# A change to a kernel

A Trainium2 kernel in Tile for eight cores. Each change is traced through the code before it is run; then its result is given, and at the end why.

## The inputs

From the reference program:

~~~python
D_MODEL = 1024
BATCH = 1
SEQ = 512
DEPTH = 2
CHUNK = 64
LEFT_CHUNKS = 8
BAND = LEFT_CHUNKS + 1
N_HEADS = 16
HEAD_DIM = D_MODEL // N_HEADS
D_ATT = N_HEADS * HEAD_DIM
REL_CLIP = 128
N_REL = 2 * REL_CLIP + 1
D_RNN = ((4 * D_MODEL // 3 + 127) // 128) * 128
RNN_BLOCKS = 16
RNN_BLOCK_DIM = D_RNN // RNN_BLOCKS
CONV_WIDTH = 4
LRU_C = 8.0
D_FF = ((8 * D_MODEL // 3 + 127) // 128) * 128
EPS = 1e-6
IN_SPLITS = (D_RNN, 2 * D_RNN, 2 * D_RNN + D_ATT, 2 * D_RNN + 2 * D_ATT,
             2 * D_RNN + 3 * D_ATT, 2 * D_RNN + 3 * D_ATT + D_MODEL)
D_IN = 2 * D_RNN + 3 * D_ATT + 2 * D_MODEL
kernel_name = "hybrid_rglru_chunkattn_macaron"
~~~

The reference program's inputs, by name, type and shape, before any split over the cores:

~~~text
x: bfloat16 [1, 512, 1024]
norm_ffn1: bfloat16 [2, 1024]
ffn1_w_gate: bfloat16 [2, 1024, 2816]
ffn1_w_up: bfloat16 [2, 1024, 2816]
ffn1_w_down: bfloat16 [2, 2816, 1024]
norm_mix: bfloat16 [2, 1024]
w_in: bfloat16 [2, 1024, 7936]
gate_bias: bfloat16 [2, 2048]
conv_w: bfloat16 [2, 4, 1408]
conv_b: bfloat16 [2, 1408]
rg_w_a: bfloat16 [2, 16, 88, 88]
rg_b_a: bfloat16 [2, 1408]
rg_w_x: bfloat16 [2, 16, 88, 88]
rg_b_x: bfloat16 [2, 1408]
rg_lambda: bfloat16 [2, 1408]
w_up_a: bfloat16 [2, 1408, 1024]
q_gain: bfloat16 [2, 64]
k_gain: bfloat16 [2, 64]
rel_table: bfloat16 [2, 16, 257]
w_up_b: bfloat16 [2, 1024, 1024]
w_out: bfloat16 [2, 1024, 1024]
norm_ffn2: bfloat16 [2, 1024]
ffn2_w_gate: bfloat16 [2, 1024, 2816]
ffn2_w_up: bfloat16 [2, 1024, 2816]
ffn2_w_down: bfloat16 [2, 2816, 1024]
~~~

## The kernel

This version passes the check below.

~~~python
import contextlib
import concourse.bass as bass
from concourse import mybir
BF = mybir.dt.bfloat16
F32 = mybir.dt.float32
HF = mybir.dt.float16
XS = 0.0625
PRIORITY = {}
ALU = mybir.AluOpType
AF = mybir.ActivationFunctionType
AX = mybir.AxisListType
CORES = ("core_a", "core_b", "hbm")
L = 2
S = 512
H = 256
D = 1024
EPS = 1e-6
FFT = (8, 8, 6)
FFB = (0, 8, 16)
def input_shard_spec():
    last3 = (None, None, CORES)
    last2 = (None, CORES)
    return {
        "ffn1_w_gate": last3, "ffn1_w_up": last3, "ffn1_w_down": last3,
        "ffn2_w_gate": last3, "ffn2_w_up": last3, "ffn2_w_down": last3,
        "norm_mix": last2, "norm_ffn2": last2,
        "conv_w": last3, "conv_b": last2,
        "rg_w_a": (None, CORES, None, None), "rg_w_x": (None, CORES, None, None),
        "rg_b_a": last2, "rg_b_x": last2, "rg_lambda": last2,
        "w_up_a": last3, "w_up_b": last3, "w_out": last3,
        "rel_table": (None, CORES, None),
    }
def kernel(tc, ins, outs):
    nc = tc.nc
    with contextlib.ExitStack() as st:
        Kernel(tc, nc, st, ins, outs[0]).run()
class Kernel:
    def __init__(self, tc, nc, st, ins, out):
        self.tc, self.nc, self.ins, self.out = tc, nc, ins, out
        self.V, self.A, self.G, self.P, self.Y = nc.vector, nc.scalar, nc.gpsimd, nc.tensor, nc.sync
        self.c = st.enter_context(tc.sbuf_pool(name="const", bufs=1))
        self.w = st.enter_context(tc.sbuf_pool(name="work", bufs=2))
        psum = st.enter_context(tc.psum_pool(name="ps", bufs=1))
        self.banks = [(0.0, psum.tile([128, 512], F32, name=f"bank{i}")) for i in range(8)]
        self.tasks, self.loads, self.lastmm = [], [], None
        self.reset_model()
        c = self.c.tile
        self.hx = c([128, 8, S], HF, name="hx")
        self.hn = c([128, 8, S], HF, name="hn")
        self.aall = c([128, 22, S], HF, name="aall")
        self.zall = c([128, 11, S], HF, name="zall")
        self.oall = c([128, 2, 8, H], HF, name="oall")
        self.mall = c([128, 8, S], HF, name="mall")
        self.ssall = c([128, 2, 8, 2], F32, name="ssall")
        self.cc = st.enter_context(tc.collective(
            replica_groups=[list(range(8))],
            shared_outs=[self.hx[:], self.aall[:], self.zall[:], self.oall[:], self.mall[:], self.ssall[:]],
            sems=72,
        ))
        self.nsem = 0
    def spawn(self, gen, cls, hh):
        name = gen.__name__
        self.tasks.append(dict(gen=gen, lab=name, lab2=f"{name}{self.layer[hh]}{hh}", cls=cls, hh=hh, ready=self.t, ev=None, kind="N", n=len(self.tasks)))
    def pri(self, t):
        return PRIORITY.get(t["lab"], 0.0) + PRIORITY.get(t["lab2"], 0.0)
    def fire(self, ev, t=None):
        self.events[ev] = self.t if t is None else t
    def loop(self):
        while self.tasks:
            best = None
            for t in self.tasks:
                if t["ev"] is not None:
                    if t["ev"] not in self.events:
                        continue
                    t["ready"], t["ev"] = max(t["ready"], self.events[t["ev"]]), None
                start = max(t["ready"], self.clk["pe"] - 0.05) if t["kind"] == "P" else t["ready"]
                key = (start + self.pri(t), t["cls"], self.prog[t["hh"]], t["n"])
                if best is None or key < best[0]:
                    best = (key, t)
            if best is None:
                raise RuntimeError(f"waiting for {[t['ev'] for t in self.tasks]}")
            t = best[1]
            key = (max(t["ready"], self.clk["pe"] - 0.05) if t["kind"] == "P" else t["ready"],)
            self.pump(key[0])
            if t["kind"] == "P" and key[0] - self.clk["pe"] > 1.0 and min(x[0] for x in self.banks) < self.clk["pe"]:
                self.t = 0.0
                p = self.bank()
                for _ in range(int((key[0] - self.clk["pe"] - 0.2) * 0.5 / 0.33)):
                    self.columns(384, self.clk["pe"])
                    self.nc.tensor.matmul(p[:, 0:384], self.zero[:, 0:128], self.zero[:], start=True, stop=True)
                self.banks.append((self.clk["pe"], p))
            self.t, self.task = t["ready"], t
            pe0 = self.clk["pe"]
            try:
                r = next(t["gen"])
            except StopIteration:
                self.tasks.remove(t)
                continue
            if self.clk["pe"] > pe0:
                self.prog[t["hh"]] += self.work
                self.work = 0.0
            t["kind"], t["ev"] = r if isinstance(r, tuple) else (r, None)
            t["ready"] = self.t
    def pump(self, now):
        while self.loads and (self.loads[0][3] is None or self.loads[0][3] in self.events):
            if self.clk["dma"] > now + max(self.depth + PRIORITY.get(self.span, 0.0), 0.3) or now < self.lastload + 0.6:
                return
            self.lastload = now
            x = self.loads.pop(0)
            if x[0] == ("mixv", 0):
                self.span = "depth1"
            if x[0] == ("gu", 0, 2):
                self.depth, self.span = 1.5, "depth2"
            if x[0] == ("mixq", 1):
                self.span = "depth3"
            self.clk["dma"] = max(self.clk["dma"], now + 1.5) + x[2]
            x[1](self.lastmm if now > 18.0 else None)
            self.loaded[x[0]] = self.clk["dma"] + 1.5
    def need(self, tag):
        while any(x[0] == tag for x in self.loads):
            x = self.loads.pop(0)
            self.clk["dma"] = max(self.clk["dma"], self.t + 1.5) + x[2]
            x[1](None)
            self.loaded[x[0]] = self.clk["dma"] + 1.5
        self.t = max(self.t, self.loaded.get(tag, 0.0))
    def op(self, eng, dur, t=None):
        start = max(self.clk[eng], (self.t if t is None else t) + 0.13)
        self.clk[eng] = self.t = start + dur
        return self.t
    def bank(self):
        n = min(range(len(self.banks)), key=lambda i: self.banks[i][0])
        t, p = self.banks.pop(n)
        self.t = max(self.t, t)
        return p
    def free(self, p):
        self.banks.append((self.t + 0.1, p))
    def bcast(self, parts, acquire, t=None):
        sem = self.cc.sems[self.nsem]
        self.nsem += 1
        inc = 0
        nbytes = 0
        for out, in_, pat, sizes in parts:
            inc += self.cc.remote_dma_broadcast_einops(out, in_, remote_sem=sem, repeat=pat, sizes=sizes)
            n = 8
            for d in in_.shape:
                n *= d
            nbytes += n * mybir.dt.size(in_.dtype)
        self.cc.wait_inc(sem, inc, acquire=[acquire])
        t = self.t if t is None else t
        self.clk["pool"] = max(self.clk["pool"], t + 0.1) + 0.05 * len(parts)
        self.clk["dma"] = max(self.clk["dma"], self.clk["pool"] + 0.4) + nbytes / 360e3
        return self.clk["dma"] + 0.25
    def mm(self, out, lhsT, rhs, start, stop):
        self.lastmm = self.nc.tensor.matmul(out, lhsT, rhs, start=start, stop=stop)
        self.columns(rhs.shape[-1], self.t)
        return self.lastmm
    def columns(self, n, t):
        start = max(self.clk["pe"], t + 0.1)
        k = int((start + 8.72) / 3.4133)
        busy = self.ticks.get(k - 1, 0) >= 3060
        d = n / (1200 if not busy else 2400 if self.ticks.get(k - 2, 0) < 3060 else 1950)
        self.ticks[k] = self.ticks.get(k, 0) + n
        self.clk["pe"] = start + d
        self.work += d
    def pe_done(self):
        self.t = self.clk["pe"] + 0.06
    @staticmethod
    def free_size(ap):
        n = 1
        for d in ap.shape[1:]:
            n *= d
        return n
    def act(self, out, in_, func, bias=0.0, scale=1.0, accum_out=None, t=None, table=0.0):
        kw = {} if accum_out is None else dict(accum_out=accum_out)
        i = self.lastact = self.nc.scalar.activation(out=out, in_=in_, func=func, bias=bias, scale=scale, **kw)
        ptr = not isinstance(bias, float) or not isinstance(scale, float)
        self.op("act", table + 0.06 + self.free_size(out) * 0.83e-3 + 0.09 * ptr + 0.09 * (accum_out is not None), t)
        return i
    def vcost(self, out, rate, t):
        self.op("dve", 0.065 + self.free_size(out) * 1.05e-3 / rate, t)
    def stt(self, out, in0, scalar, in1, op0, op1, t=None):
        self.vcost(out, 1, t)
        return self.V.scalar_tensor_tensor(out=out, in0=in0, scalar=scalar, in1=in1, op0=op0, op1=op1)
    def tt(self, out, in0, in1, op, rate=1, t=None):
        self.vcost(out, rate, t)
        return self.V.tensor_tensor(out=out, in0=in0, in1=in1, op=op)
    def ts(self, out, in0, scalar1, scalar2, op0, op1=None, rate=2, t=None):
        self.vcost(out, rate, t)
        kw = {} if op1 is None else dict(op1=op1)
        return self.V.tensor_scalar(out=out, in0=in0, scalar1=scalar1, scalar2=scalar2, op0=op0, **kw)
    def cp(self, out, in_, rate=1, t=None):
        self.vcost(out, rate, t)
        return self.V.tensor_copy(out, in_)
    def gtt(self, out, in0, in1, op, t=None):
        self.op("pool", 0.255 + self.free_size(out) * 1.665e-3, t)
        return self.G.tensor_tensor(out=out, in0=in0, in1=in1, op=op)
    def square(self, opt, out, in_, rate):
        opt = PRIORITY.get(opt, 0)
        if opt == 1:
            self.gtt(out, in_, in_, ALU.mult)
        elif opt == 2:
            self.tt(out, in_, in_, ALU.mult, rate=rate)
        else:
            self.act(out, in_, AF.Square)
    def pow(self, out, in_):
        self.op("pool", 0.4 + 0.155 * self.free_size(out))
        return self.G.tensor_tensor(out=out, in0=in_, in1=self.mh[:, 0:self.free_size(out)], op=ALU.pow)
    def reset_model(self):
        self.clk = dict(pe=0.0, dve=0.0, act=0.0, pool=0.0, dma=0.0)
        self.t, self.work, self.lastload = 0.0, 0.0, 0.0
        self.ticks = {}
        self.events, self.loaded = {}, {}
        self.prog = [0.0, 5.0]
        self.layer = [0, 0]
        self.depth, self.span = 3.0, "depth0"
    def setup(self):
        c, ins, Y, A, G, V = self.c.tile, self.ins, self.Y, self.A, self.G, self.V
        xv = ins["x"][0].rearrange("(a p) d -> p a d", p=128)
        self.alloc_weights()
        self.xt = self.spare[:, 0:4096].rearrange("p (a d) -> p a d", a=4)
        wg, wu, wd = self.W[0, 1]
        g8 = c([8, 128], BF, name="g8")
        Y.dma_start(out=g8[:], in_=ins["norm_ffn1"][0].rearrange("(k p) -> k p", p=128))
        A.dma_start(out=self.xt[:, 0], in_=xv[:, 0])
        Y.dma_start(out=self.xt[:, 1], in_=xv[:, 1])
        A.dma_start(out=wg, in_=ins["ffn1_w_gate"][0].rearrange("(k p) c -> p k c", p=128))
        Y.dma_start(out=wu, in_=ins["ffn1_w_up"][0].rearrange("(k p) c -> p k c", p=128))
        Y.dma_start(out=self.xt[:, 2:4], in_=xv[:, 2:4])
        self.nc.scalar.preload_act_table_set("exp_and_others")
        ident = self.ident = c([128, 128], BF, name="ident")
        flip = self.flip = c([128, 128], BF, name="flip")
        for t, base, step in ((ident, 0, -1), (flip, -127, 1)):
            G.memset(t[:], 0.0)
            G.affine_select(out=t[:], in_=t[:], compare_op=ALU.not_equal, fill=1.0, base=base,
                            pattern=[[step, 128]], channel_multiplier=1)
        self.zero = c([128, 384], BF, name="zero")
        V.memset(self.zero[:], 0.0)
        self.ones = c([128, 1], BF, name="ones")
        V.memset(self.ones[:], 1.0)
        self.hsel = c([128, 2], BF, name="hsel")
        V.memset(self.hsel[:], 0.0)
        V.memset(self.hsel[0:64, 0:1], 1.0)
        V.memset(self.hsel[64:128, 1:2], 1.0)
        self.mh = c([128, 8], F32, name="mh")
        V.memset(self.mh[:], -0.5)
        self.r128 = c([32, 128], BF, name="r128")
        V.memset(self.r128[:], 0.0)
        V.memset(self.pad, 0.0)
        self.g0 = c([128, 8], F32, name="g0")
        p = self.bank()
        pb = p[:].bitcast(BF)
        self.P.transpose(pb[:, 0:8], g8[:], ident[0:8, 0:8])
        V.tensor_scalar(out=self.g0[:], in0=pb[:, 0:8], scalar1=XS, scalar2=None, op0=ALU.mult)
        self.free(p)
        self.xbuf = c([88, 2, 3 + S], HF, name="xbuf")
        self.cw = c([88, L, 4, 2, 88], BF, name="cw")
        V.memset(self.xbuf[:, :, 0:3], 0.0)
        self.hr = c([88, 2, S], F32, name="hr")
        self.kT = c([128, S], HF, name="kT")
        self.vt = c([128, 4, 128], HF, name="vt")
        self.xT = c([128, S], F32, name="xT")
        self.xo = c([128, 4, 128], BF, name="xo")
        self.r88 = c([32, 88], BF, name="r88")
        self.rq = c([4, 64], BF, name="rq")
        self.rt = c([4, 257], BF, name="rt")
        self.junk = self.spare2[:, 1024:2048]
    def load_early(self):
        ins, G, r128 = self.ins, self.G, self.r128
        G.dma_start(out=r128[17:19], in_=ins["norm_mix"][:, :])
        G.dma_start(out=r128[19:21], in_=ins["norm_ffn2"][:, :])
        G.dma_start(out=self.rt[:], in_=ins["rel_table"][:, :, :].rearrange("l h n -> (l h) n"))
        rq = self.rq
        G.dma_start(out=rq[0:2], in_=ins["q_gain"][:, :])
        G.dma_start(out=rq[2:4], in_=ins["k_gain"][:, :])
        G.dma_start(out=self.r88[0:16], in_=ins["conv_w"][:, :, :].rearrange("l j (b p) -> (l j b) p", p=88))
        self.pid = self.Y.partition_id()
        self.apid = self.A.partition_id()
    def load_params(self):
        ins, Y, G = self.ins, self.Y, self.G
        r88, r128 = self.r88, self.r128
        pid = self.pid
        Y.dma_start(out=r128[16:17], in_=ins["norm_ffn1"][1:2, bass.ds(pid * 128, 128)])
        Y.dma_start(out=r128[21:25], in_=ins["gate_bias"][:, :].rearrange("l (g d) -> (l g) d", g=2)[:, bass.ds(pid * 128, 128)])
        for n, k in enumerate(("conv_b", "rg_b_a", "rg_b_x", "rg_lambda")):
            (Y if n else G).dma_start(out=r88[16 + 4 * n:20 + 4 * n], in_=ins[k][:, :].rearrange("l (b p) -> (l b) p", p=88))
    def params(self):
        c, V, ident = self.c.tile, self.V, self.ident
        p = self.bank()
        pb = p[:].bitcast(BF)
        for a in range(4):
            self.P.transpose(pb[:, 128 * a:128 * a + 128], self.xo[:, a, :], ident[:])
        self.P.transpose(pb[:88, 512:544], self.r88[:], ident[0:32, 0:32])
        self.P.transpose(pb[:, 544:576], self.r128[:], ident[0:32, 0:32])
        for h in range(2):
            self.P.transpose(pb[64 * h:64 * h + 64, 576:580], self.rq[:], ident[0:4, 0:4])
        V.tensor_copy(self.xT[:], pb[:, 0:512])
        self.p88 = c([88, 32], F32, name="p88")
        V.tensor_copy(self.p88[:], pb[:88, 512:544])
        self.p128 = c([128, 36], F32, name="p128")
        V.tensor_copy(self.p128[:], pb[:, 544:580])
        self.free(p)
        self.gb = c([128, 4], F32, name="gb")
        V.tensor_scalar(out=self.gb[:], in0=self.p128[:, 21:25], scalar1=0.5, scalar2=None, op0=ALU.mult)
        self.qg = c([128, 2], F32, name="qg")
        V.tensor_scalar(out=self.qg[:], in0=self.p128[:, 32:34], scalar1=0.125, scalar2=None, op0=ALU.mult)
        self.rb = c([88, 8], F32, name="rb")
        V.tensor_scalar(out=self.rb[:], in0=self.p88[:, 20:28], scalar1=0.5, scalar2=None, op0=ALU.mult)
    def decays(self):
        c, V = self.c.tile, self.V
        lam = self.p88[:, 28:32]
        t1, t2, t3 = (c([88, 4], F32, name=f"sp{i}") for i in range(3))
        self.c1 = c([88, 4], F32, name="c1")
        self.c2 = c([88, 4], F32, name="c2")
        self.stt(t1[:], lam, -1.0, lam, ALU.mult, ALU.min)
        self.act(t2[:], t1[:], AF.Exp)
        self.act(t3[:], t2[:], AF.Ln, bias=1.0, table=1.3)
        self.op("act", 1.3)
        yield "N"
        V.tensor_scalar(out=t1[:], in0=lam, scalar1=-1.0, scalar2=0.0, op0=ALU.mult, op1=ALU.max)
        V.tensor_tensor(out=t2[:], in0=t1[:], in1=t3[:], op=ALU.add)
        V.tensor_scalar(out=self.c1[:], in0=t2[:], scalar1=-4.0, scalar2=None, op0=ALU.mult)
        V.tensor_scalar(out=self.c2[:], in0=t2[:], scalar1=-8.0, scalar2=None, op0=ALU.mult)
    def setup_bias(self):
        c, V, G = self.c.tile, self.V, self.G
        rt = self.rt
        ext = c([4, 384], BF, name="ext")
        V.tensor_copy(ext[:, 0:128], rt[:, 256:257].to_broadcast([4, 128]))
        V.tensor_copy(ext[:, 128:383], rt[:, 255:0:-1])
        V.memset(ext[:, 383:384], 0.0)
        dram = self.nc.dram_tensor("rel_ext", [4, 384], BF, kind="Internal")
        self.Y.dma_start(out=dram[:, :], in_=ext[:])
        self.rel_ext = dram
    def load_toep(self):
        dram = self.rel_ext
        self.toep = self.spare2[:, 0:1024].rearrange("p (n c) -> p n c", n=4)
        for n in range(4):
            self.Y.dma_start(out=self.toep[:, n, :], in_=bass.AP(tensor=dram, offset=n * 384, ap=[[1, 128], [1, 256]]))
        self.bias = self.c.tile([128, 4, 4, 128], BF, name="bias")
    def bias_tiles(self, n):
        V = self.V
        p = self.bank()
        self.mm(p[:, 0:256], self.flip[:], self.toep[:, n, :], True, True)
        V.tensor_copy(self.bias[:, n, 2:4, :], p[:, 0:256].rearrange("p (a b) -> p a b", a=2))
        V.tensor_copy(self.bias[:, n, 0:2, :], p[:, 0:1].unsqueeze(2).to_broadcast([128, 2, 128]))
        V.memset(self.bias[0:64, n, 3, 64:128], -1e30)
        self.free(p)
    def alloc_weights(self):
        c = self.c.tile
        self.W = {}
        for f in (1, 2):
            gu = c([128, 2, 8, 352], BF, name=f"wgu{f}")
            ws = (gu[:, 0], gu[:, 1], c([128, 22, 128], BF, name=f"wd{f}"))
            self.spare = gu[:].rearrange("p a k c -> p (a k c)")
            self.spare2 = ws[2][:].rearrange("p s c -> p (s c)")
            for l in range(L):
                self.W[l, f] = ws
        mx = dict(
            a=c([128, 8, 2, 120], BF, name="wab"), c=c([128, 8, 128], BF, name="wc"),
            q=c([128, 8, 5, 128], BF, name="wq"),
            ua=c([128, 11, 128], BF, name="ua"), ub=c([128, 8, 128], BF, name="ub"),
            o=c([128, 8, 128], BF, name="wo"),
            ra=c([88, 2, 88], BF, name="ra"), rx=c([88, 2, 88], BF, name="rx"))
        for l in range(L):
            self.W[l, "m"] = mx
        self.pad = mx["a"][:, :, :, 88:96]
    def q(self, tag, out, in_, cost, gate=None):
        def emit(after):
            d = self.Y.dma_start(out=out, in_=in_())
            if after is not None:
                self.tc.add_manual_dep(d.ins, after.ins.name, mybir.DependencyInfo(mybir.DependencyClass.Sync, mybir.DependencyReason.DATA), reason="pace")
        self.loads.append((tag, emit, cost, gate))
    def q_gu(self, l, f, gate=None):
        wg, wu, _ = self.W[l, f]
        for k in (0, 4):
            for w, n in ((wg, "gate"), (wu, "up")):
                self.q(("gu", l, f), w[:, k:k + 4], lambda k=k, n=n: self.ins[f"ffn{f}_w_{n}"][l].rearrange("(k p) c -> p k c", p=128)[:, k:k + 4], 1.1, gate)
    def q_down(self, l, f, gate=None):
        wd = self.W[l, f][2]
        for F, B, t in zip(FFT, FFB, range(3)):
            def src(F=F, t=t):
                v = self.ins[f"ffn{f}_w_down"][l].rearrange("(r c) n -> r c n", c=352)[:, 128 * t:128 * t + 16 * F, :]
                return v.rearrange("r (q f) n -> r q f n", q=16)
            self.q(("down", l, f), wd[:, B:B + F, :], src, 0.75, gate)
    def q_mix(self, l, gate=None):
        w, ins = self.W[l, "m"], self.ins
        wi = lambda: ins["w_in"][l].rearrange("(k p) c -> p k c", p=128)
        col = lambda mul, base, n: (lambda: wi()[:, :, bass.ds(self.pid * mul + base, n)])
        g = f"free:in:{gate}" if gate is not None else None
        for n in range(2):
            self.q(("mixq", l), w["q"][:, :, n, :], col(128, 2816 + 1024 * n, 128), 1.45, g)
        for b in range(2):
            self.q(("mixa", l), w["a"][:, :, b, 0:88], col(176, 88 * b, 88), 1.0, g)
            self.q(("mixa", l), w["a"][:, :, b, 96:120], col(176, 1408 + 88 * b + 64, 24), 0.45, g)
        self.q(("mixv", l), w["q"][:, :, 2, :], col(128, 2816 + 2048, 128), 1.45, g)
        for b in range(2):
            self.q(("mixc", l), w["c"][:, :, 64 * b:64 * b + 64], col(176, 1408 + 88 * b, 64), 0.73, g)
        for n in (3, 4):
            self.q(("mixg", l), w["q"][:, :, n, :], col(128, 2816 + 1024 * n, 128), 1.45, g)
        g = f"free:mix:{gate}" if gate is not None else None
        self.q(("rg", l), w["ra"][:], lambda: ins["rg_w_a"][l].rearrange("b i j -> i b j"), 0.17, g)
        self.q(("rg", l), w["rx"][:], lambda: ins["rg_w_x"][l].rearrange("b i j -> i b j"), 0.17, g)
        for b in range(2):
            self.q(("up", l), w["ua"][64 * b:64 * b + 64],
                   lambda b=b: ins["w_up_a"][l].rearrange("(r b q s) c -> b r q s c", r=8, b=2, q=8)[b], 0.55, g)
        self.q(("up", l), w["ub"][:], lambda: ins["w_up_b"][l].rearrange("(p s) c -> p s c", s=8), 0.8, g)
        self.q(("up", l), w["o"][:], lambda: ins["w_out"][l].rearrange("(p s) c -> p s c", s=8), 0.8, g)
    def start(self, hh):
        xt = self.xt
        ss = self.w.tile([128, 2], F32, name="ss0")
        def squares():
            for j in range(2):
                yield ("N", f"x{2 * hh + j}")
                self.act(self.junk, xt[:, 2 * hh + j], AF.Square, accum_out=ss[:, j:j + 1])
            yield "N"
            yield from self.rnorm(0, 1, hh, ss)
        self.spawn(squares(), 0, hh)
        for a in (2 * hh, 2 * hh + 1):
            yield ("P", f"x{a}")
            p = self.bank()
            pb = p[:].bitcast(BF).rearrange("p (k t) -> p k t", k=8)
            for k in range(8):
                self.P.transpose(pb[:, k, :], xt[:, a, 128 * k:128 * k + 128], self.ident[:])
            self.op("pe", 0.5)
            yield "N"
            self.tt(self.hx[:, :, 128 * a:128 * a + 128], pb, self.g0[:].unsqueeze(2).to_broadcast([128, 8, 128]), ALU.mult)
            self.free(p)
        self.fire(f"hx:0:1:{hh}")
    def rnorm(self, l, f, hh, tot=None):
        key = f"{l}:{f}:{hh}"
        T = slice(H * hh, H * hh + H)
        e = self.w.tile([128, 2], F32, name="e", bufs=4)
        if tot is None:
            yield ("N", f"ss:{key}")
            tot = self.w.tile([128, 2], F32, name="tot")
            self.V.tensor_reduce(out=tot[:], in_=self.ssall[:, hh].rearrange("p r t -> p t r"), op=ALU.add, axis=AX.X)
            self.op("dve", 0.085)
        self.ts(e[:], tot[:], 1.0 / D, EPS, ALU.mult, ALU.add)
        r = self.w.tile([128, 2], HF, name="r")
        self.pow(r[:], e[:])
        self.e[l, f, hh] = e
        yield "P"
        p = self.bank()
        for j in range(2):
            self.mm(p[:, 128 * j:128 * j + 128], r[:, j:j + 1].to_broadcast([128, 128]), self.ident[:], True, True)
        self.pe_done()
        yield "N"
        R = self.R[hh] = self.w.tile([128, H], HF, name=f"R{hh}")
        self.act(R[:], p[:, 0:H], AF.Copy, scale=1.0 / XS)
        self.free(p)
        self.fire(f"R:{key}")
        yield ("N", f"hx:{key}")
        for c in range(4):
            self.tt(self.hn[:, 2 * c:2 * c + 2, T], self.hx[:, 2 * c:2 * c + 2, T],
                    R[:].unsqueeze(1).to_broadcast([128, 2, H]), ALU.mult, rate=2)
            if c == 1:
                ready = self.t + 0.15
        self.fire(f"hn:{key}", ready)
    def gu(self, l, f, hh):
        wg, wu, _ = self.W[l, f]
        key = f"{l}:{f}:{hh}"
        T = slice(H * hh, H * hh + H)
        wt = self.w.tile
        yield ("P", f"hx:{key}")
        self.need(("gu", l, f))
        first = (l, f, hh) == (0, 1, 0)
        for t in range(3):
            F, B = FFT[t], FFB[t]
            m = 16 * F
            raw = t == 0 and not self.soon(f"hn:{key}")
            src = self.hx if raw else self.hn
            if first and t == 1:
                continue
            p = self.bank()
            for i, w in enumerate((wg, wu)):
                if first and t == 0:
                    yield ("P", ("g0", "u0")[i])
                    p1 = p1 if i else self.bank()
                    for k in range(8):
                        self.mm(p[:m, H * i:H * i + H], w[:, k, 0:m], src[:, k, T], k == 0, k == 7)
                    if i:
                        self.pe_done()
                        self.spawn(self.gu_evac(l, f, hh, 0, p, raw), 0, hh)
                    yield "P"
                    for k in range(8):
                        self.mm(p1[:, H * i:H * i + H], w[:, k, m:2 * m], src[:, k, T], k == 0, k == 7)
                    continue
                for k in range(8):
                    self.mm(p[:m, H * i:H * i + H], w[:, k, 128 * t:128 * t + m], src[:, k, T], k == 0, k == 7)
                if i == 0:
                    yield "P"
            self.pe_done()
            if first and t == 0:
                self.spawn(self.gu_evac(l, f, hh, 1, p1, raw), 0, hh)
            else:
                self.spawn(self.gu_evac(l, f, hh, t, p, raw), 0, hh)
            if t == 0:
                yield ("P", f"hn:{key}")
            elif t == 1:
                yield "P"
        if hh == 1:
            self.fire(f"free:gu:{l}:{f}")
    def soon(self, ev):
        return ev in self.events and self.events[ev] < max(self.t, self.clk["pe"]) + 0.2
    def gu_evac(self, l, f, hh, t, p, raw):
        key = f"{l}:{f}:{hh}"
        T = slice(H * hh, H * hh + H)
        wt = self.w.tile
        F, B = FFT[t], FFB[t]
        m = 16 * F
        if raw:
            yield ("N", f"R:{key}")
            g = wt([128, 2, H], F32, name="gr")
            for i in range(2):
                self.tt(g[:m, i], p[:m, H * i:H * i + H], self.R[hh][:m], ALU.mult)
            gate, up = g[:m, 0], g[:m, 1]
        else:
            yield "N"
            gate, up = p[:m, 0:H], p[:m, H:2 * H]
        th = wt([128, H], F32, name="th")
        self.act(th[:m], gate, AF.Tanh, scale=0.5)
        yield "N"
        s = wt([128, H], F32, name="sg")
        self.stt(s[:m], th[:m], 1.0, gate, ALU.add, ALU.mult)
        a = wt([128, H], HF, name="aown", bufs=4)
        self.stt(a[:m], s[:m], 0.125, up, ALU.mult, ALU.mult)
        self.free(p)
        yield "N"
        self.fire(f"a{t}:{key}", self.bcast([(self.aall[:, B:B + F, T], a[:m], "R (q f) t -> S (R q) f t", dict(q=16, f=F))],
                                            self.aall[:, B:B + F, T]))
    def down(self, l, f, hh, nxt):
        wd = self.W[l, f][2]
        key = f"{l}:{f}:{hh}"
        T = slice(H * hh, H * hh + H)
        yield ("P", f"a0:{key}")
        self.need(("down", l, f))
        if nxt is None:
            yield from self.last(l, f, hh)
            return
        p = self.bank()
        for t in range(3):
            if t:
                yield ("P", f"a{t}:{key}")
            for s in range(FFB[t], FFB[t] + FFT[t]):
                self.mm(p[:, 0:H], wd[:, s, :], self.aall[:, s, T], s == 0, s == 21)
        self.pe_done()
        if hh == 1:
            self.fire(f"free:down:{l}:{f}")
        yield "N"
        yield from self.post(hh, p, 2.0, nxt)
    def split_x(self, hh):
        T = slice(H * hh, H * hh + H)
        x = self.xT[:, T]
        hi, lo = (self.w.tile([128, H], BF, name=n) for n in ("xhi", "xlo"))
        self.ts(hi[:], x, 0.5, None, ALU.mult)
        self.stt(lo[:], x, 0.5, hi[:], ALU.mult, ALU.subtract)
        self.s["x", hh] = hi, lo
    def last(self, l, f, hh):
        wd = self.W[l, f][2]
        key = f"{l}:{f}:{hh}"
        ps = [self.bank() for _ in range(2)]
        toks = [slice(H * hh + 128 * j, H * hh + 128 * j + 128) for j in range(2)]
        for j in range(2):
            for n, x in enumerate(self.s["x", hh]):
                self.mm(ps[j][:, 0:128], x[:, 128 * j:128 * j + 128], self.ident[:], n == 0, False)
        for t in range(3):
            if t:
                yield ("P", f"a{t}:{key}")
            for j in range(2):
                for s in range(FFB[t], FFB[t] + FFT[t]):
                    self.mm(ps[j][:, 0:128], self.aall[:, s, toks[j]], wd[:, s, :], False, s == 21)
                if t == 2:
                    self.pe_done()
                    self.spawn(self.store(ps[j], toks[j], hh, j), 0, hh)
                    if j == 0:
                        yield "P"
    def store(self, p, tok, hh, j):
        yield "N"
        xs = self.w.tile([128, 128], BF, name="xs")
        if j:
            self.ts(xs[:], p[:, 0:128], 2.0, None, ALU.mult, rate=1)
        else:
            self.act(xs[:], p[:, 0:128], AF.Copy, scale=2.0)
        self.free(p)
        dst = self.oall[:].bitcast(BF)[:, hh].rearrange("p s t -> p (s t)")[:, 1024 * j:1024 * j + 1024].rearrange("p (r d) -> p r d", r=8)
        self.bcast([(dst, xs[:], "R p d -> S p R d", None)], dst)
        (self.A if j and hh else self.Y).dma_start(out=self.out[0, tok, :], in_=dst.rearrange("p r d -> p (r d)"))
    def post(self, hh, p, scale, nxt):
        l, f, gcol = nxt
        key = f"{l}:{f}:{hh}"
        T = slice(H * hh, H * hh + H)
        x = self.xT[:, T]
        self.stt(x, p[:, 0:H], scale, x, ALU.mult, ALU.add)
        self.free(p)
        t0 = self.t
        xg = self.w.tile([128, H], HF, name="xg")
        self.ts(xg[:], x, self.p128[:, gcol:gcol + 1], XS, ALU.mult, ALU.mult, rate=1.5)
        self.fire(f"hx:{key}", self.bcast([(self.hx[:, :, T], xg[:], "R p t -> S p R t", None)], self.hx[:, :, T]))
        sq = self.w.tile([128, H], BF, name="sq")
        self.act(sq[:], x, AF.Square, t=t0)
        yield "P"
        q = self.bank()
        for j in range(2):
            self.mm(q[:, j:j + 1], sq[:, 128 * j:128 * j + 128], self.ones[:], True, True)
        self.pe_done()
        yield "N"
        ss = self.w.tile([128, 2], F32, name="ss")
        self.cp(ss[:], q[:, 0:2])
        self.free(q)
        self.fire(f"ss:{key}", self.bcast([(self.ssall[:, hh], ss[:], "R p t -> S p R t", None)], self.ssall[:, hh]) + 0.1)
        yield "N"
        if (l, f) == (L - 1, 2):
            self.split_x(hh)
    def mixin(self, l, hh):
        w = self.W[l, "m"]
        key = f"{l}:m:{hh}"
        T = slice(H * hh, H * hh + H)
        s = self.s[l, hh] = {}
        yield ("P", f"hx:{key}")
        self.need(("mixq", l))
        pqk = s["pqk"] = self.bank()
        for n in range(2):
            for k in range(8):
                self.mm(pqk[:, H * n:H * n + H], w["q"][:, k, n, :], self.hx[:, k, T], k == 0, k == 7)
            if n == 0:
                yield "P"
        self.pe_done()
        self.spawn(self.qknorm(l, hh), 0, hh)
        yield "P"
        pab = self.bank()
        self.need(("mixa", l))
        y = s["y"] = self.w.tile([88, 2, H], HF, name="y")
        raw = not self.soon(f"hn:{key}")
        src = self.hx if raw else self.hn
        for b in range(2):
            for k in range(8):
                self.mm(pab[:120, H * b:H * b + H], w["a"][:, k, b, :], src[:, k, T], k == 0, k == 7)
            if b == 0:
                yield "P"
        self.pe_done()
        def evac_ab():
            if not raw:
                yield "N"
                self.act(self.xbuf[:, :, 3 + H * hh:3 + H * hh + H], pab[0:88, :].rearrange("p (b t) -> p b t", b=2), AF.Copy)
                for b in range(2):
                    self.fire(f"xr{b}:{key}")
                yield "N"
                self.act(y[64:88], pab[96:120, :].rearrange("p (b t) -> p b t", b=2), AF.Copy)
                self.free(pab)
                return
            yield ("N", f"R:{key}")
            for b in range(2):
                self.tt(self.xbuf[:, b, 3 + H * hh:3 + H * hh + H], pab[0:88, H * b:H * b + H], self.R[hh][0:88], ALU.mult)
                self.fire(f"xr{b}:{key}")
            yield "N"
            for b in range(2):
                self.tt(y[64:88, b], pab[96:120, H * b:H * b + H], self.R[hh][96:120], ALU.mult)
            self.free(pab)
        self.spawn(evac_ab(), 0, hh)
        yield ("P", f"hn:{key}")
        proj = lambda out, lhs: [self.mm(out, lhs(k), self.hn[:, k, T], k == 0, k == 7) for k in range(8)]
        pv = self.bank()
        self.need(("mixv", l))
        for j in range(2):
            o = pv[:, 128 * j:128 * j + 128]
            for k in range(8):
                self.mm(o, self.hn[:, k, H * hh + 128 * j:H * hh + 128 * j + 128], w["q"][:, k, 2, :], k == 0, k == 7)
        self.pe_done()
        def evac_v():
            self.act(self.vt[:, 2 * hh:2 * hh + 2, :], pv[:, 0:H].rearrange("p (a d) -> p a d", a=2), AF.Copy)
            self.free(pv)
            self.fire(f"v:{key}")
            yield "N"
        self.spawn(evac_v(), 0, hh)
        yield "P"
        pc = self.bank()
        self.need(("mixc", l))
        proj(pc[:, 0:H], lambda k: w["c"][:, k, :])
        self.pe_done()
        def evac_c():
            t0 = self.t
            for b in range(2):
                self.act(y[0:64, b, :], pc[64 * b:64 * b + 64, 0:H], AF.Copy, t=t0)
            self.free(pc)
            self.fire(f"y:{key}")
            yield "N"
        self.spawn(evac_c(), 0, hh)
        yield "P"
        pg = self.bank()
        self.need(("mixg", l))
        for g in range(2):
            proj(pg[:, H * g:H * g + H], lambda k: w["q"][:, k, 3 + g, :])
            if g == 0:
                yield "P"
        self.pe_done()
        if hh == 1:
            self.fire(f"free:in:{l}")
        yield "N"
        gt = s["g"] = self.w.tile([128, 2, H], F32, name="gt")
        t0 = self.t
        for g in range(2):
            self.act(gt[:, g, :], pg[:, H * g:H * g + H], AF.Tanh, bias=self.gb[:, 2 * l + g:2 * l + g + 1], scale=0.5, t=t0)
        self.free(pg)
    def qknorm(self, l, hh):
        s = self.s[l, hh]
        key = f"{l}:m:{hh}"
        T = slice(H * hh, H * hh + H)
        pqk = s["pqk"]
        sq = self.w.tile([128, 2 * H], BF, name="sqqk")
        self.act(sq[:], pqk[:], AF.Square)
        t1 = self.t
        qs = self.w.tile([128, 2 * H], F32, name="qs")
        self.act(qs[:], pqk[:], AF.Copy, t=t1)
        self.free(pqk)
        self.t = t1
        yield "P"
        q8 = self.bank()
        for j in range(4):
            self.mm(q8[:, 2 * j:2 * j + 2], sq[:, 128 * j:128 * j + 128], self.hsel[:], True, True)
        self.pe_done()
        yield ("N", f"R:{key}")
        e2 = self.w.tile([128, 2], F32, name="e2")
        self.ts(e2[:], self.e[l, "m", hh][:], EPS * XS * XS, None, ALU.mult)
        v8 = self.w.tile([128, 8], F32, name="v8")
        for n in range(2):
            self.stt(v8[:, 4 * n:4 * n + 4].rearrange("p (j h) -> p j h", j=2), q8[:, 4 * n:4 * n + 4].rearrange("p (j h) -> p j h", j=2),
                     1.0 / 64, e2[:].unsqueeze(2).to_broadcast([128, 2, 2]), ALU.mult, ALU.add)
        self.free(q8)
        hi = self.w.tile([128, 8], HF, name="r8h")
        self.pow(hi[:], v8[:])
        yield "P"
        p = self.bank()
        for j in range(4):
            for h in range(2):
                o = p[64 * h:64 * h + 64, 128 * j:128 * j + 128]
                c = 2 * j + h
                self.mm(o, hi[:, c:c + 1].to_broadcast([128, 64]), self.ident[:], True, True)
        self.pe_done()
        yield "N"
        qn = s["q"] = self.w.tile([128, H], HF, name="qn")
        self.stt(qn[:], qs[:, 0:H], self.qg[:, l:l + 1], p[:, 0:H], ALU.mult, ALU.mult)
        self.stt(self.kT[:, T], qs[:, H:2 * H], self.p128[:, 34 + l:35 + l], p[:, H:2 * H], ALU.mult, ALU.mult)
        self.free(p)
        self.fire(f"qk:{key}")
    def rnn(self, l, hh):
        key = f"{l}:m:{hh}"
        T0 = H * hh
        T = slice(T0, T0 + H)
        wt = self.w.tile
        w, V = self.W[l, "m"], self.V
        t = {n: wt([88, 2, H], HF if n == "xc" else F32, name=n) for n in ("xc", "thr", "thi", "ra2", "ys")}
        xc, a, a2, u, ys, gy = (t[n] for n in ("xc", "thr", "ra2", "thi", "ys", "ys"))
        def block(b):
            i = 2 * l + b
            yield ("P", f"cw{l}")
            yield ("P", f"xr{b}:{key}")
            p = self.bank()
            for j in range(4):
                self.mm(p[:88, 0:H], self.cw[:, l, j, b], self.xbuf[:, b, T0 + j:T0 + j + H], j == 0, j == 3)
            self.pe_done()
            yield "N"
            yield ("N", "decays")
            self.act(xc[:, b, :], p[:88, 0:H], AF.Identity, bias=self.p88[:, 16 + i:17 + i])
            self.free(p)
            yield "P"
            self.need(("rg", l))
            p = self.bank()
            self.mm(p[:88, 0:H], w["ra"][:, b, :], xc[:, b, :], True, True)
            self.mm(p[:88, H:2 * H], w["rx"][:, b, :], xc[:, b, :], True, True)
            self.pe_done()
            yield "N"
            self.act(t["thr"][:, b, :], p[:88, 0:H], AF.Tanh, bias=self.rb[:, i:i + 1], scale=0.5)
            t1 = self.t
            self.act(t["thi"][:, b, :], p[:88, H:2 * H], AF.Tanh, bias=self.rb[:, 4 + i:5 + i], scale=0.5)
            self.free(p)
            yield "N"
            if PRIORITY.get(f"opt_a{l}{hh}", 0):
                self.act(a[:, b, :], t["thr"][:, b, :], AF.Exp, bias=self.c1[:, i:i + 1], scale=self.c1[:, i:i + 1], t=t1)
                yield "N"
                self.square(f"opt_a{l}{hh}", a2[:, b, :], a[:, b, :], 1)
                self.fire(f"e{b}:{key}")
            else:
                self.act(a2[:, b, :], t["thr"][:, b, :], AF.Exp, bias=self.c2[:, i:i + 1], scale=self.c2[:, i:i + 1], t=t1)
                t1 = self.t
                self.act(a[:, b, :], t["thr"][:, b, :], AF.Exp, bias=self.c1[:, i:i + 1], scale=self.c1[:, i:i + 1], t=t1)
                self.fire(f"e{b}:{key}", t1)
            yield "N"
            self.stt(u[:, b], t["thi"][:, b], 1.0, xc[:, b], ALU.add, ALU.mult)
        for b in range(2):
            self.spawn(block(b), 0, hh)
        def gelu():
            yield ("N", f"y:{key}")
            y = self.s[l, hh]["y"]
            K = 0.044715
            self.square(f"opt_gelu{l}{hh}", ys[:], y[:], 2)
            yield "N"
            self.stt(ys[:], ys[:], 1.0 / K, y[:], ALU.add, ALU.mult)
            yield "N"
            self.act(ys[:], ys[:], AF.Tanh, scale=K * 0.7978845608028654)
            yield "N"
            self.stt(gy[:], ys[:], 1.0, y[:], ALU.add, ALU.mult)
            self.fire(f"gy:{key}")
        self.spawn(gelu(), 0, hh)
        yield ("N", f"e0:{key}")
        yield ("N", f"e1:{key}")
        self.act(a2[:], a2[:], AF.Sqrt, bias=1.0, scale=-1.0, table=1.3)
        self.clk["act"] += 1.3
        yield ("N", f"hr:{l}") if hh else "N"
        z = wt([88, 2, H], HF, name="z", bufs=1)
        for b in range(2):
            self.tt(u[:, b], u[:, b], a2[:, b], ALU.mult)
            yield "N"
            init = 0.0 if hh == 0 else self.hr[:, b, T0 - 1:T0]
            V.tensor_tensor_scan(out=self.hr[:, b, T], data0=a[:, b, :], data1=u[:, b, :], initial=init, op0=ALU.mult, op1=ALU.add)
            self.op("dve", 0.58)
            yield "N"
        if hh == 0:
            self.fire(f"hr:{l}")
        yield ("N", f"gy:{key}")
        self.tt(z[:], gy[:], self.hr[:, :, T], ALU.mult)
        yield "N"
        self.fire(f"z:{key}", self.bcast([(self.zall[64 * b:64 * b + 64, :, T], z[:, b, :], "R (q s) t -> S (R q) s t", dict(q=8, s=11))
                                          for b in range(2)], self.zall[:, :, T]))
    def attn(self, l, hh):
        key = f"{l}:m:{hh}"
        for h in range(hh + 1):
            yield ("P", f"qk:{l}:m:{h}")
        s = self.s[l, hh]
        s["po"] = self.bank()
        s["left"] = 4
        for i in (2 * hh, 2 * hh + 1):
            for h in range(2):
                self.spawn(self.unit(l, hh, i, h), 0, hh)
                self.tasks[-1]["kind"] = "P"
    def unit(self, l, hh, i, h):
        s = self.s[l, hh]
        key = f"{l}:m:{hh}"
        wt = self.w.tile
        n = 128 * (i + 1)
        c0 = 128 * (i - 2 * hh)
        qc = slice(c0, c0 + 128)
        hs = slice(64 * h, 64 * h + 64)
        po = s["po"]
        p = self.bank()
        self.mm(p[:, 0:n], s["q"][hs, qc], self.kT[hs, 0:n], True, True)
        self.pe_done()
        yield ("N", f"bias{2 * l + h}")
        mx = wt([128, 1], F32, name="mx", bufs=4)
        self.V.tensor_tensor_reduce(out=p[:, 0:n], in0=p[:, 0:n],
                                    in1=self.bias[:, 2 * l + h, 3 - i:4, :].rearrange("p a b -> p (a b)"),
                                    scale=-1.0, scalar=3.0e38, op0=ALU.add, op1=ALU.min, accum_out=mx[:])
        self.vcost(p[:, 0:n], 1, None)
        yield "N"
        pe = wt([128, 512], HF, name="pe", bufs=4)
        sm = wt([128, 1], F32, name="sm", bufs=4)
        self.act(pe[:, 0:n], p[:, 0:n], AF.Exp, bias=mx[:], scale=-1.0, accum_out=sm[:])
        self.free(p)
        yield "N"
        ri = wt([128, 1], F32, name="ri", bufs=4)
        self.V.reciprocal(out=ri[:], in_=sm[:])
        self.op("dve", 0.075)
        dg = wt([128, 128], HF, name="dga", bufs=4)
        self.ts(dg[:], self.ident[:], ri[:], None, ALU.mult, rate=1.4)
        yield ("P", f"v:{key}")
        p = self.bank()
        for j in range(i + 1):
            self.mm(p[:, 128 * j:128 * j + 128], pe[:, 128 * j:128 * j + 128], dg[:], True, True)
        self.pe_done()
        yield "N"
        pS = wt([128, 512], HF, name="pS", bufs=4)
        if h and not PRIORITY.get(f"opt_s{l}{hh}", 0) or PRIORITY.get(f"opt_s{l}{hh}", 0) == 2:
            self.cp(pS[:, 0:n], p[:, 0:n])
        else:
            self.act(pS[:, 0:n], p[:, 0:n], AF.Copy)
        self.free(p)
        yield "P"
        for j in range(i + 1):
            self.mm(po[hs, qc], self.vt[:, j, hs], pS[:, 128 * j:128 * j + 128], j == 0, j == i)
        self.pe_done()
        s["left"] -= 1
        if not s["left"]:
            yield "N"
            T = slice(H * hh, H * hh + H)
            o = wt([128, H], HF, name="o")
            self.act(o[:], po[:, 0:H], AF.Copy)
            self.free(po)
            yield "N"
            self.fire(f"o:{key}", self.bcast([(self.oall[:, hh], o[:], "R (q s) t -> S (R q) s t", dict(q=16, s=8))], self.oall[:, hh]))
    def up(self, l, hh):
        w = self.W[l, "m"]
        key = f"{l}:m:{hh}"
        T = slice(H * hh, H * hh + H)
        wt = self.w.tile
        yield ("P", f"o:{key}")
        s = self.s[l, hh]
        self.need(("up", l))
        g = s["g"]
        p = self.bank()
        for r in range(8):
            self.mm(p[:, 0:H], w["ub"][:, r, :], self.oall[:, hh, r], r == 0, r == 7)
        self.pe_done()
        yield "N"
        t2 = wt([128, H], F32, name="t2")
        self.stt(t2[:], g[:, 1, :], 1.0, p[:, 0:H], ALU.add, ALU.mult)
        self.free(p)
        yield ("P", f"z:{key}")
        p = self.bank()
        for r in range(11):
            self.mm(p[:, 0:H], w["ua"][:, r, :], self.zall[:, r, T], r == 0, r == 10)
        self.pe_done()
        yield "N"
        t1 = wt([128, H], F32, name="t1", bufs=1)
        self.stt(t1[:], g[:, 0, :], 1.0, p[:, 0:H], ALU.add, ALU.mult)
        self.free(p)
        m = wt([128, H], HF, name="m")
        self.stt(m[:], t1[:], 0.25, t2[:], ALU.mult, ALU.add)
        self.fire(f"m:{key}", self.bcast([(self.mall[:, :, T], m[:], "R (q s) t -> S (R q) s t", dict(q=16, s=8))], self.mall[:, :, T]))
        yield ("P", f"m:{key}")
        p = self.bank()
        for r in range(8):
            self.mm(p[:, 0:H], w["o"][:, r, :], self.mall[:, r, T], r == 0, r == 7)
        self.pe_done()
        if hh == 1:
            self.fire(f"free:mix:{l}")
        yield "N"
        yield from self.post(hh, p, 0.5, (l, 2, 19 + l))
    def misc(self):
        self.spawn(self.bias_task(), 0, 0)
        yield ("N", "x3")
        yield "N"
        self.nc.scalar.activation(out=self.xo[:], in_=self.xt[:, :, bass.ds(self.apid * 128, 128)], func=AF.Copy)
        self.op("act", 0.5)
        yield ("P", "par")
        self.op("pe", 0.3)
        self.op("dve", 1.6)
        self.params()
        self.fire("params")
        yield "N"
        for l in range(L):
            self.tt(self.cw[:, l].rearrange("p j b c -> p (j b) c"), self.ident[0:88, 0:88].unsqueeze(1).to_broadcast([88, 8, 88]),
                    self.p88[:, 8 * l:8 * l + 8].unsqueeze(2).to_broadcast([88, 8, 88]), ALU.mult)
            self.fire(f"cw{l}")
            yield "N"
        yield ("N", "a2:0:1:1")
        yield from self.decays()
        self.op("dve", 0.4)
        self.fire("decays")
    def bias_task(self):
        yield ("N", "rel")
        self.setup_bias()
        self.op("dve", 0.5)
        self.t += 8
        yield "N"
        self.load_toep()
        self.t += 8
        for n in range(4):
            yield "P"
            self.bias_tiles(n)
            self.op("pe", 0.13)
            self.op("dve", 0.65)
            self.fire(f"bias{n}")
            self.t += 0.5
    def half(self, hh):
        def stage(name):
            self.task["lab"] = f"{name}{l}{hh}"
        for l in range(L):
            self.layer[hh] = l
            if l:
                self.spawn(self.rnorm(l, 1, hh), 0, hh)
            stage("gu1")
            yield from self.gu(l, 1, hh)
            yield ("P", "params")
            stage("down1")
            yield from self.down(l, 1, hh, (l, "m", 17 + l))
            self.spawn(self.rnorm(l, "m", hh), 0, hh)
            self.spawn(self.rnn(l, hh), 0, hh)
            self.spawn(self.attn(l, hh), 0, hh)
            stage("mixin")
            yield from self.mixin(l, hh)
            stage("up")
            yield from self.up(l, hh)
            self.spawn(self.rnorm(l, 2, hh), 0, hh)
            stage("gu2")
            yield from self.gu(l, 2, hh)
            stage("down2")
            yield from self.down(l, 2, hh, (1, 1, 16) if l == 0 else None)
    def run(self):
        self.s, self.e, self.R = {}, {}, {}
        self.setup()
        self.load_early()
        self.q_down(0, 1)
        self.q_mix(0)
        self.q_gu(0, 2)
        self.q_down(0, 2)
        self.q_gu(1, 1, "free:gu:0:1")
        self.q_down(1, 1, "free:down:0:1")
        self.q_mix(1, 0)
        self.q_gu(1, 2, "free:gu:0:2")
        self.q_down(1, 2, "free:down:0:2")
        self.reset_model()
        self.clk["dma"] = 9.1
        for _ in range(5):
            x = self.loads.pop(0)
            x[1](None)
            self.clk["dma"] += x[2]
            self.loaded[x[0]] = self.clk["dma"] + 1.5
        self.load_params()
        self.events.update({"x0": 4.3, "x1": 5.1, "x2": 10.0, "x3": 10.0, "par": 17.0, "rel": 12.0, "g0": 7.2, "u0": 9.35})
        self.loaded["gu", 0, 1] = 0.0
        self.spawn(self.start(0), 0, 0)
        self.spawn(self.half(0), 1, 0)
        self.spawn(self.start(1), 0, 1)
        self.spawn(self.half(1), 1, 1)
        self.spawn(self.misc(), 0, 0)
        with self.tc.manual_schedule():
            self.loop()
        print("model", {k: round(v, 1) for k, v in self.clk.items()})
~~~

## The check

Each version is built for the chip and then run in the instruction-level simulator with its race detector on. The run must end, and the outputs must be finite and agree with the reference within bounds. A version can fail by a data race, a semaphore race, a deadlock, NaN or inf, wrong values, a read of memory that it has not written, or a refusal by the build. The simulator fills memory that was never written with NaN and refuses most reads of bytes that still belong to an earlier tile. Tile gives a tile its slot at its first write; tiles of one tag take their slots in the order in which the code first writes them, while other ready work may be reordered; a deadlock over slots is found when the kernel is built. The race detector takes semaphore waits and drains, with what follows from them, as order. Queue order serves between TensorE's matmuls and transposes, except in the row-tile case below; on another engine it does not order a compute instruction's write after an earlier compute instruction's read, whatever the distance. It also counts as data races, when nothing orders them, two engines on one PSUM bank and 32-partition quadrant, reads included; two matmuls from different row tiles of one tiling mode into one bank and quadrant; and two Pool instructions in which different Q7 cores both read or both write the same 16 partitions, the cores being counted from each operand's start partition. A wait on an engine's compute instruction covers its earlier compute instructions. Most reads of SBUF or PSUM bytes last written under another tensor's name are refused, padding included.

## Change 1, to the kernel above

~~~diff
--- before.py
+++ after.py
@@ -5,7 +5,7 @@
 F32 = mybir.dt.float32
 HF = mybir.dt.float16
 XS = 0.0625
-PRIORITY = {}
+PRIORITY = {'attn': -1.3, 'attn00': 0.9, 'attn01': -1.2, 'block11': -0.1, 'depth0': 2.7, 'depth1': -0.3, 'down100': -0.6, 'down111': -0.1, 'down200': -0.2, 'down210': 0.4, 'down211': 1.6, 'evac_ab': -1.0, 'evac_ab00': 2.3, 'evac_ab01': 1.7, 'evac_ab10': -2.5, 'evac_ab11': 0.2, 'evac_c': 0.7, 'evac_c00': 0.3, 'evac_c01': -0.5, 'evac_c11': -0.7, 'evac_v00': -0.5, 'evac_v01': -5.1, 'gates': -2.1, 'gelu00': 0.7, 'gelu01': 0.7, 'gelu10': 0.8, 'gelu11': 0.8, 'gu100': -2.5, 'gu200': 0.7, 'gu_evac11': 0.9, 'misc': 0.2, 'opt_a01': 1, 'opt_a10': 1, 'opt_a11': 2, 'opt_gelu00': 1, 'opt_gelu01': 2, 'opt_gelu10': 1, 'opt_gelu11': 1, 'opt_s01': 1, 'opt_s10': 1, 'opt_s11': 1, 'qknorm00': -0.7, 'qknorm11': -0.1, 'rnorm01': -1.0, 'rnorm11': -0.4, 'squares': -0.2, 'start': -0.3, 'store00': -2.1, 'store01': -0.1, 'store10': 3.3, 'store11': -0.9, 'unit': -0.1, 'unit01': -0.7, 'up00': -1.1, 'up11': -0.4}
 ALU = mybir.AluOpType
 AF = mybir.ActivationFunctionType
 AX = mybir.AxisListType
@@ -114,7 +114,7 @@
             if x[0] == ("mixq", 1):
                 self.span = "depth3"
             self.clk["dma"] = max(self.clk["dma"], now + 1.5) + x[2]
-            x[1](self.lastmm if now > 18.0 else None)
+            x[1](self.lastmm if now > 9.5 else None)
             self.loaded[x[0]] = self.clk["dma"] + 1.5
     def need(self, tag):
         while any(x[0] == tag for x in self.loads):
~~~

### Trace

1. Hunk 1 replaces `PRIORITY = {}` with a table. Its entries act through `pri`, `pump` (`depth0`, `depth1`), `square` (`opt_a*`, `opt_gelu*`) and the `opt_a*` and `opt_s*` tests. They alter trace order, the engine of some squares and PSUM copies, and load timing. Hunk 2 moves the threshold for passing `self.lastmm` to a load from 18.0 to 9.5. No tile, tag, shape or semaphore count changes.

2. `opt_a01`, `opt_a10` = 1 and `opt_a11` = 2. Does the new branch keep the value? `a` is `t["thr"]`, so `self.act(a[:, b, :], t["thr"][:, b, :], AF.Exp, ...)` works in place, giving exp(c1·thr + c1). The old form used c2, and `decays` scales c1 by -4 and c2 by -8, so squaring a gives a2. Nothing reads `thr` after it is overwritten. `e{b}` fires after the square is traced, so the Sqrt follows both blocks' writes.

3. Are the squares legal? Option 1 calls `gtt` on `a2`/`a`, float32 SBUF tiles [88, 2, 256]. `opt_gelu` 1 calls it on float32 `ys` and fp16 `y`, also SBUF. The Trainium skill's PSUM page bars GpSimd from PSUM only, and no PSUM operand is here. Blocks b=0 and b=1 use different columns of the same partitions on Pool; one instruction's cores each keep their own 16 partitions, all starting at partition 0, so no cross-core case arises.

4. `opt_s01`, `opt_s10`, `opt_s11` = 1. The test `h and not 1 or 1 == 2` is False, so both heads take `self.act(pS..., AF.Copy)`. ScalarE reads the float32 PSUM bank and writes fp16 SBUF, as h=0 already did; legal.

5. Hunk 2: can a load wait for a matmul that needs the load? `lastmm` is always a matmul already traced, and `emit` returns a bare DMA where it is None. A matmul traced earlier needs only Sync-queue DMAs traced earlier, such as `toep`. No cycle closes.

6. Do earlier loads overwrite bytes that alias? `xt` lies in `wgu2`, `toep` and `junk` in `wd2`. After five pops the DMA clock is 9.1 + 2.25 + 2.9 = 14.25. The mix, rg and up loads add 2.9 + 1.45 + 1.46 + 2.9 + 0.34 + 2.7 = 11.75, giving 26.0 before broadcasts. `depth0` gives 5.7, but `mixv` at once switches to `depth1` = 2.7, so `gu(0,2)` cannot pop before about now = 23. The `xt` reads become ready near 10, so they stand first.

7. For `down(0,2)`: the gu loads bring the clock to 30.4, and each `aall` broadcast of a full 128-partition tile adds 128·256·2·8/360e3 = 1.46. Several precede it, putting the pop in the high thirties. `bias_tiles` runs from about 29 to 35. The gap is narrow, but neither `depth2` nor the bias task's priority changes; the order holds on this estimate.

8. `gelu` waits only for `y:key`, fired by `evac_c`, yet rows `y[64:88]` come from `evac_ab`, which `evac_ab00` now delays. Could the square be traced first? Half 0, layer 0: `evac_ab` carries -1.0 + 2.3 = +1.3. With R at time 0 and hn taking the Vector engine to about 1.9, its second step is ready near 2.7, key near 4.0. `evac_c` needs hn (1.08), 2048 columns of v and 2048 of c, about 2.1, then +1.0: key near 4.3. `gelu` comes after two copies, plus 0.7: near 4.7. The rows are written about 0.7 microsecond earlier. Half 1 has +0.7, and layer 1 has -3.5 and -0.8, so the margin there is wider. A Vector backlog could narrow it, though one ahead of hn would also delay hn and therefore `evac_c`.

9. Slots and banks: can a reorder place a tile's third first write before the first tile's reader? `th` is read by the step after its write, and `gu_evac11` shifts all its tasks alike. Units have four slots per tag, `o` apart, with `unit01` and `attn01` moved forward only about a microsecond against halves several apart. Eight banks with two `po` and the projections leave room in the usual interleaving; the full model run cannot be done by hand.

10. `evac_v01` at -5.1 moves a consumer earlier, but the task exists only after `pv` is traced; readers wait on `v:key`.

11. Forecast: values and engines hold. The riskiest access is `gelu` reading `y[64:88]`, held by the key arithmetic of step 8. Remaining risk lies in bank or slot interleavings.

Verdict before the run: it passes the check (chance of passing: 75 in 100).

### Result

The version passed the check.

## Why change 1 passed

A near version read memory that it had not written, or went out of bounds:

~~~text
concourse.bass_interp.WorkerFailure: Worker process crashed during simulation: 1 (exit code 1), 2 (exit code 1), 3 (exit code 1), 4 (exit code 1), 5 (exit code 1), 7 (exit code 1), 8 (exit code 1)
Worker 1 raised RuntimeError: Attempt to read data for sbuf tensor y_830 (id: 144) accessed memory that's partially uninitialized
(The other workers' errors are in this exception's `raised`, and on stderr.)
~~~

From that version to this one:

~~~diff
--- before.py
+++ after.py
@@ -6,5 +6,5 @@
 HF = mybir.dt.float16
 XS = 0.0625
-PRIORITY = {'attn': -0.2, 'attn00': -4.6, 'attn01': 2.1, 'attn11': -0.1, 'block01': 1.2, 'depth1': -1.5, 'down110': -0.4, 'down201': -0.3, 'down210': 0.6, 'down211': 3.2, 'evac_ab01': 2.1, 'evac_ab11': -3.0, 'evac_c': -1.9, 'evac_c00': 2.4, 'evac_c11': 0.4, 'evac_v': 0.4, 'evac_v00': -0.9, 'evac_v01': -1.5, 'evac_v10': 1.5, 'gates': 1.6, 'gelu00': -1.4, 'gelu10': 0.3, 'gu101': 0.1, 'gu200': 0.8, 'gu201': -0.5, 'gu_evac00': -0.8, 'mixin01': 0.5, 'opt_a00': 2, 'opt_a10': 1, 'opt_a11': 1, 'opt_gelu01': 1, 'opt_gelu10': 2, 'opt_gelu11': 2, 'opt_s00': 2, 'opt_s11': 2, 'qknorm00': -0.1, 'qknorm11': -0.3, 'rnn': 0.7, 'rnn01': -0.6, 'rnn10': -0.9, 'rnn11': -1.6, 'rnorm11': -0.4, 'store00': -4.4, 'store01': -1.5, 'store11': 0.2, 'unit01': 0.4}
+PRIORITY = {'attn': -1.3, 'attn00': 0.9, 'attn01': -1.2, 'block11': -0.1, 'depth0': 2.7, 'depth1': -0.3, 'down100': -0.6, 'down111': -0.1, 'down200': -0.2, 'down210': 0.4, 'down211': 1.6, 'evac_ab': -1.0, 'evac_ab00': 2.3, 'evac_ab01': 1.7, 'evac_ab10': -2.5, 'evac_ab11': 0.2, 'evac_c': 0.7, 'evac_c00': 0.3, 'evac_c01': -0.5, 'evac_c11': -0.7, 'evac_v00': -0.5, 'evac_v01': -5.1, 'gates': -2.1, 'gelu00': 0.7, 'gelu01': 0.7, 'gelu10': 0.8, 'gelu11': 0.8, 'gu100': -2.5, 'gu200': 0.7, 'gu_evac11': 0.9, 'misc': 0.2, 'opt_a01': 1, 'opt_a10': 1, 'opt_a11': 2, 'opt_gelu00': 1, 'opt_gelu01': 2, 'opt_gelu10': 1, 'opt_gelu11': 1, 'opt_s01': 1, 'opt_s10': 1, 'opt_s11': 1, 'qknorm00': -0.7, 'qknorm11': -0.1, 'rnorm01': -1.0, 'rnorm11': -0.4, 'squares': -0.2, 'start': -0.3, 'store00': -2.1, 'store01': -0.1, 'store10': 3.3, 'store11': -0.9, 'unit': -0.1, 'unit01': -0.7, 'up00': -1.1, 'up11': -0.4}
 ALU = mybir.AluOpType
 AF = mybir.ActivationFunctionType
@@ -115,5 +115,5 @@
                 self.span = "depth3"
             self.clk["dma"] = max(self.clk["dma"], now + 1.5) + x[2]
-            x[1](self.lastmm if now > 18.0 else None)
+            x[1](self.lastmm if now > 9.5 else None)
             self.loaded[x[0]] = self.clk["dma"] + 1.5
     def need(self, tag):
~~~

The weakest place is `y`. Its rows come from two tasks: `evac_c` writes `y[0:64, b, :]` and fires `y:{key}`, while `evac_ab` writes `y[64:88]` and fires nothing for it. `gelu` waits only on `("N", f"y:{key}")` and then squares all of `y[:]`. Whether the rows exist by then rests on the trace order that `loop` takes from ready time plus `pri`.

The near version stopped on exactly such a tile: "sbuf tensor y_830 ... partially uninitialized". Its table has `'evac_ab01': 2.1` with `'evac_c': -1.9`, a spread of 4.0 that can put the square before the write of `y[64:88]` in half 1 of layer 0. Which half it was is not shown: the message names the tile and not the half, and `'gelu00': -1.4` also moves half 0's square forward. The passing table gives half 1 of layer 0 +0.7 for `evac_ab`, +0.2 for `evac_c` and +0.7 for `gelu01`. In half 0 of layer 0, `evac_ab` stands at +1.3, `evac_c` at +1.0 and `gelu00` at +0.7, and `evac_c` starts only after the v and c projections, which are traced later than the ab ones. In layer 1 `evac_ab` stands at -3.5 and -0.8, against +0.8 for `gelu`. So the rows are written first.

The new squares on Pool take SBUF operands only, and the loads paced from 9.5 wait on `lastmm`, a matmul already traced.

On a chip. No chip run of this version is shown, and a pass in the simulator leaves that open.

The trace in hindsight. The forecast was right, and step 8 decided it by finding the unguarded `y[64:88]`.

Step 6 is false in "`mixv` at once switches to `depth1` = 2.7". The first five pops are three `down` and two `mixq` loads taken in `run`, so `mixv` is popped by `pump` only after four `mixa` loads, with `depth0` = 5.7 still in force. The later estimate for `gu(0,2)` stands.

Step 9 is false in "only about a microsecond" for `attn01`: `pri` adds both labels, so that task carries -1.3 - 1.2 = -2.5, while the units of that half carry -0.8.

Steps 7 and 9 rested on estimated times. The pass settles, for the simulator, the aliasing, slot and bank doubts left there.

To carry over. When a priority table reorders tracing, list each tile written by two tasks and check that every reader of both parts waits for both events, or that the keys still place both writes first.
